# A change to a kernel

A Trainium2 kernel in Tile for eight cores. Each change is traced through the code before it is run; then its result is given, and at the end why.

## The reference

~~~python
import math
import jax, jax.numpy as jnp
from jax import lax
import numpy as np
D_MODEL = 2048
BATCH = 1
SEQ = 512
DEPTH = 1
GRID_W = 64
HEAD_DIM = 128
MIX_WIDTH = D_MODEL
NA_WIDTH = MIX_WIDTH // 2
DA_WIDTH = MIX_WIDTH - NA_WIDTH
NA_HEADS = NA_WIDTH // HEAD_DIM
DA_HEADS = DA_WIDTH // HEAD_DIM
DA_QK_DIM = HEAD_DIM // 2
NA_WIN_ROWS_MAX = 8
NA_WIN_COLS = 16
T5_BUCKETS = 32
T5_MAX_DIST = 128
D_FF = -(-8 * D_MODEL // (3 * 256)) * 256
Q_BLOCK = 128
EPS = 1e-6
PROJ_WIDTH = 3 * NA_WIDTH + 2 * DA_HEADS * 2 * DA_QK_DIM + DA_WIDTH
kernel_name = "hybrid_na_diffattn_adaln_block"
def rms_norm(x, g):
    xf = x.astype(jnp.float32)
    y = xf * lax.rsqrt(jnp.mean(xf * xf, axis=-1, keepdims=True) + EPS)
    return (y * g.astype(jnp.float32)).astype(x.dtype)
def neighbourhood_attention(q, k, v, rpb):
    B, S, H, dh = q.shape
    rows = S // GRID_W
    kr = min(NA_WIN_ROWS_MAX, rows)
    kc = NA_WIN_COLS
    qg = q.reshape(B, rows, GRID_W, H, dh)
    kg = k.reshape(B, rows, GRID_W, H, dh)
    vg = v.reshape(B, rows, GRID_W, H, dh)
    r = jnp.arange(rows)
    row_start = jnp.clip(r - kr // 2, 0, rows - kr)
    key_rows = row_start[:, None] + jnp.arange(kr)[None, :]
    k_band = kg[:, key_rows]
    v_band = vg[:, key_rows]
    cidx = jnp.arange(GRID_W)
    col_start = jnp.clip(cidx - kc // 2, 0, GRID_W - kc)
    in_win = (cidx[None, :] >= col_start[:, None]) & (cidx[None, :] < col_start[:, None] + kc)
    rel_r = key_rows - r[:, None] + NA_WIN_ROWS_MAX - 1
    rel_c = jnp.clip(cidx[None, :] - cidx[:, None], -(kc - 1), kc - 1) + NA_WIN_COLS - 1
    bias = rpb.astype(jnp.float32)[:, rel_r[:, None, :, None], rel_c[None, :, None, :]]
    s = jnp.einsum('brqhd,brjkhd->bhrqjk', qg, k_band).astype(jnp.float32) * (dh ** -0.5)
    s = s + bias[None]
    s = jnp.where(in_win[:, None, :], s, -jnp.inf)
    p = jax.nn.softmax(s.reshape(B, H, rows, GRID_W, kr * GRID_W), axis=-1)
    p = p.reshape(B, H, rows, GRID_W, kr, GRID_W).astype(v.dtype)
    o = jnp.einsum('bhrqjk,brjkhd->brqhd', p, v_band)
    return o.reshape(B, S, H * dh)
def t5_bucket(rel):
    nb = T5_BUCKETS // 2
    ret = jnp.where(rel > 0, nb, 0)
    n = jnp.abs(rel)
    max_exact = nb // 2
    nf = jnp.maximum(n, 1).astype(jnp.float32)
    large = max_exact + (jnp.log(nf / max_exact) / math.log(T5_MAX_DIST / max_exact)
                         * (nb - max_exact)).astype(jnp.int32)
    large = jnp.minimum(large, nb - 1)
    return ret + jnp.where(n < max_exact, n, large)
def differential_attention(q, k, v, t5_table, lam):
    B, S, H, _, dq = q.shape
    nblk = S // Q_BLOCK
    kpos = jnp.arange(S)
    q_blocks = jnp.moveaxis(q.reshape(B, nblk, Q_BLOCK, H, 2, dq), 1, 0)
    starts = jnp.arange(nblk) * Q_BLOCK
    table = t5_table.astype(jnp.float32)
    scale = dq ** -0.5
    def block_fn(args):
        qb, start = args
        qpos = start + jnp.arange(Q_BLOCK)
        bias = jnp.transpose(table[t5_bucket(kpos[None, :] - qpos[:, None])], (2, 0, 1))
        s = jnp.einsum('bqhmd,bkhmd->bhmqk', qb, k).astype(jnp.float32) * scale
        s = s + bias[None, :, None]
        p = jax.nn.softmax(s, axis=-1)
        a = (p[:, :, 0] - lam * p[:, :, 1]).astype(v.dtype)
        return jnp.einsum('bhqk,bkhd->bqhd', a, v)
    o = lax.map(block_fn, (q_blocks, starts))
    return jnp.moveaxis(o, 0, 1).reshape(B, S, H, v.shape[-1])
def setup_float32(seed: int = 0) -> dict:
    key = jax.random.key(0)
    ks = jax.random.split(key, 20)
    f32 = jnp.float32
    D = D_MODEL
    nrm = lambda k, shape, s: jax.random.normal(k, shape, f32) * s
    return {
        "x": nrm(ks[0], (BATCH, SEQ, D), 1.0),
        "c": nrm(ks[1], (BATCH, D), 1.0),
        "w_ada": nrm(ks[2], (DEPTH, D, 6 * D), 0.5 * D ** -0.5),
        "b_ada": nrm(ks[3], (DEPTH, 6 * D), 0.01),
        "norm1_g": 1.0 + nrm(ks[4], (DEPTH, D), 0.02),
        "w_in": nrm(ks[5], (DEPTH, D, PROJ_WIDTH), D ** -0.5),
        "na_rpb": nrm(ks[6], (DEPTH, NA_HEADS, 2 * NA_WIN_ROWS_MAX - 1, 2 * NA_WIN_COLS - 1), 0.5),
        "na_out_g": 1.0 + nrm(ks[7], (DEPTH, NA_WIDTH), 0.02),
        "da_lambda": nrm(ks[8], (DEPTH, 4, DA_QK_DIM), 0.1),
        "da_subln_g": 1.0 + nrm(ks[9], (DEPTH, HEAD_DIM), 0.02),
        "t5_table": nrm(ks[10], (T5_BUCKETS, DA_HEADS), 0.5),
        "w_out": nrm(ks[11], (DEPTH, MIX_WIDTH, D), MIX_WIDTH ** -0.5),
        "norm2_g": 1.0 + nrm(ks[12], (DEPTH, D), 0.02),
        "w_gate": nrm(ks[13], (DEPTH, D, D_FF), D ** -0.5),
        "w_up": nrm(ks[14], (DEPTH, D, D_FF), D ** -0.5),
        "w_down": nrm(ks[15], (DEPTH, D_FF, D), D_FF ** -0.5),
        "final_g": 1.0 + nrm(ks[16], (D,), 0.02),
    }
def reference_float32(x, c, w_ada, b_ada, norm1_g, w_in, na_rpb, na_out_g, da_lambda, da_subln_g,
              t5_table, w_out, norm2_g, w_gate, w_up, w_down, final_g):
    B, S, D = x.shape
    cs = jax.nn.silu(c)
    o1 = NA_WIDTH
    o2 = o1 + NA_WIDTH
    o3 = o2 + NA_WIDTH
    o4 = o3 + DA_HEADS * 2 * DA_QK_DIM
    o5 = o4 + DA_HEADS * 2 * DA_QK_DIM
    for layer in range(DEPTH):
        mod = cs @ w_ada[layer] + b_ada[layer]
        sh1, sc1, g1, sh2, sc2, g2 = jnp.split(mod, 6, axis=-1)
        h = rms_norm(x, norm1_g[layer]) * (1 + sc1[:, None]) + sh1[:, None]
        proj = h @ w_in[layer]
        na_q = proj[..., :o1].reshape(B, S, NA_HEADS, HEAD_DIM)
        na_k = proj[..., o1:o2].reshape(B, S, NA_HEADS, HEAD_DIM)
        na_v = proj[..., o2:o3].reshape(B, S, NA_HEADS, HEAD_DIM)
        da_q = proj[..., o3:o4].reshape(B, S, DA_HEADS, 2, DA_QK_DIM)
        da_k = proj[..., o4:o5].reshape(B, S, DA_HEADS, 2, DA_QK_DIM)
        da_v = proj[..., o5:].reshape(B, S, DA_HEADS, HEAD_DIM)
        na_o = rms_norm(neighbourhood_attention(na_q, na_k, na_v, na_rpb[layer]), na_out_g[layer])
        lam_init = 0.8 - 0.6 * math.exp(-0.3 * layer)
        lp = da_lambda[layer].astype(jnp.float32)
        lam = jnp.exp(jnp.sum(lp[0] * lp[1])) - jnp.exp(jnp.sum(lp[2] * lp[3])) + lam_init
        da_o = differential_attention(da_q, da_k, da_v, t5_table, lam)
        da_o = (rms_norm(da_o, da_subln_g[layer]) * (1.0 - lam_init)).reshape(B, S, DA_WIDTH)
        mix = jnp.concatenate([na_o, da_o], axis=-1) @ w_out[layer]
        x = x + g1[:, None] * mix
        h2 = rms_norm(x, norm2_g[layer]) * (1 + sc2[:, None]) + sh2[:, None]
        ff = (jax.nn.silu(h2 @ w_gate[layer]) * (h2 @ w_up[layer])) @ w_down[layer]
        x = x + g2[:, None] * ff
    return rms_norm(x, final_g)
_drawn_inputs = setup_float32
def setup_float32(seed=0):
    import zlib
    import numpy as np
    out = dict(_drawn_inputs(seed))
    spreads = {}
    factors = {'b_ada': 3.978,
     'norm1_g': 8.0,
     'na_out_g': 8.0,
     'da_lambda': 5.745,
     'da_subln_g': 8.0,
     't5_table': 2.825,
     'norm2_g': 8.0,
     'final_g': 2.906}
    for name, (base, spread) in spreads.items():
        noise = np.random.default_rng([zlib.crc32(name.encode()), seed]).standard_normal(out[name].shape)
        drawn = base * np.exp(spread * noise) if base else spread * noise
        out[name] = __import__('jax').numpy.asarray(drawn.astype(out[name].dtype))
    for name, factor in factors.items():
        out[name] = (out[name] * factor).astype(out[name].dtype)
    return out
def setup_inputs():
    return {k: jnp.asarray(v).astype(jnp.bfloat16) for k, v in setup_float32(0).items()}
def reference(**inputs):
    out = reference_float32(**{k: v.astype(jnp.float32) for k, v in inputs.items()})
    return jax.tree.map(lambda v: v.astype(jnp.bfloat16), out)
~~~

## The kernel

This version passes the check below. Parts that the changes do not touch are left out, as marked.

~~~python
import concourse.bass as bass
from concourse import mybir
BF = mybir.dt.bfloat16
HF = mybir.dt.float16
F32 = mybir.dt.float32
AF = mybir.ActivationFunctionType
OP = mybir.AluOpType
AX = mybir.AxisListType
EPS = 1e-6
NEG = -1.0e30
ALL = ("core_a", "core_b", "hbm")
T5_STARTS = [(-511, 15), (-90, 14), (-63, 13), (-45, 12), (-31, 11), (-22, 10), (-15, 9), (-11, 8),
             (-7, 7), (-6, 6), (-5, 5), (-4, 4), (-3, 3), (-2, 2), (-1, 1), (0, 0), (1, 17), (2, 18),
             (3, 19), (4, 20), (5, 21), (6, 22), (7, 23), (8, 24), (12, 25), (16, 26), (23, 27),
             (32, 28), (46, 29), (64, 30), (91, 31), (512, -1)]
def input_shard_spec():
    return {
        "x": (None, ALL, None),
        "na_rpb": (None, ALL, None, None),
        "na_out_g": (None, ALL),
        "t5_table": (None, ALL),
        "w_out": (None, None, ALL),
# ... lines 23 to 28 left out
def kernel(tc, ins, outs):
    nc = tc.nc
    V, S, G, T, Y = nc.vector, nc.scalar, nc.gpsimd, nc.tensor, nc.sync
# ... lines 32 to 34 left out
    def dep(a, b, sync=True):
        if not sync:
            return
        tc.add_manual_dep(a.ins, b.ins.name, mybir.DependencyInfo(
            mybir.DependencyClass.Sync if sync else mybir.DependencyClass.NoSync,
            mybir.DependencyReason.DATA), reason="order")
    queue = []
    def load(dst, src, depth=4, after=None):
        i = Y.dma_start(out=dst, in_=src)
        if len(queue) >= depth:
            dep(i, queue[-depth])
        if after is not None:
            dep(i, after)
        queue.append(i)
        return i
    PEo = tc.manual_schedule()
    with (tc.sbuf_pool(name="sb", bufs=1) as sb,
          tc.psum_pool(name="ps", bufs=1) as ps,
          tc.tile_pool(name="dr", bufs=1, space=bass.MemoryType.DRAM) as dr,
          PEo):
        NB = {"pj": 3, "sc": 2, "tr": 2, "mi": 1}
        def bank(shape, dt, name, tag="mi"):
            return ps.tile(shape, dt, name=name, tag=tag, bufs=NB[tag])
        MA = sb.tile([128, 8, 2], F32, name="MA")
        MB = sb.tile([128, 8, 2], F32, name="MB")
        M2 = sb.tile([128, 8, 4], F32, name="M2")
        ODA = sb.tile([128, 8, 512], BF, name="ODA", tag="r6", bufs=2)
        ONA = sb.tile([128, 8, 512], BF, name="ONA", tag="r6", bufs=2)
        SNA = sb.tile([128, 512], BF, name="SNA")
        X2R = sb.tile([128, 2, 8, 2, 256], BF, name="X2R", tag="r7", bufs=1)
        S2R = sb.tile([128, 2, 256], BF, name="S2R")
        XG = sb.tile([128, 8192], HF, name="XG", tag="r2", bufs=2)
        xo = sb.tile([64, 8, 256], BF, name="xo")
        arena = sb.tile([128, 12736], BF, name="arena", tag="r5", bufs=1)
        apos = [0]
        def at(n, dt=HF):
            o = apos[0]
            apos[0] += n
            assert apos[0] <= 12736
            return arena[:, o:o + n].bitcast(dt)
        with tc.collective(replica_groups=cores, sems=19, stream="one",
                           shared_outs=[MA[:], MB[:], M2[:], ODA[:], ONA[:], SNA[:], X2R[:], S2R[:], XG[:], xo[:]]) as c1:
            S.preload_act_table_set("natural_log_exp_and_others")
            epsc = sb.tile([128, 1], F32, name="epsc")
            V.memset(epsc[:], EPS)
            def rsqrt(dst, src, scale=1.0, bias=None, tmp=None):
                tmp = dst if tmp is None else tmp
                S.activation(tmp, src, AF.Ln, scale=scale, bias=epsc[:] if bias is None else bias)
                S.activation(dst, tmp, AF.Exp, scale=-0.5)
            def gather(cc, k, dst, src, pat="R p f -> S p R f"):
                inc = cc.remote_dma_broadcast_einops(dst, src, remote_sem=cc.sems[k], repeat=pat)
                cc.wait_inc(cc.sems[k], inc, acquire=[dst])
            xa = sb.tile([64, 2048], BF, name="xa", tag="ffa")
            xn = sb.tile([64, 2048], HF, name="xn", tag="ffb")
            xs = sb.tile([128, 16, 64], HF, name="xs", tag="k4")
            S.dma_start(out=xa[:], in_=ins["x"][0])
            cg = sb.tile([32, 128], BF, name="cg")
            S.dma_start(out=cg[0:16, :], in_=ins["c"][0].rearrange("(k p) -> k p", p=128))
            S.dma_start(out=cg[16:32, :], in_=ins["norm1_g"][0].rearrange("(k p) -> k p", p=128))
            trow = sb.tile([1, 32], BF, name="trow")
            S.dma_start(out=trow[:], in_=ins["t5_table"][:, :].rearrange("a b -> b a"))
            grow = sb.tile([4, 128], BF, name="grow")
            rp = sb.tile([15, 31], BF, name="rp")
# ... lines 98 to 100 left out
            brow = sb.tile([2, 256], BF, name="brow")
            brow2 = sb.tile([4, 256], BF, name="brow2")
            ad1 = [sb.tile([128, 16, 256], BF, name=f"ad1{s}", tag="r4", bufs=2) for s in range(2)]
            winv = ins["w_in"][0].rearrange("(k p) (s f) -> p k s f", p=128, s=6)
            wi = sb.tile([128, 16, 6, 128], BF, name="wi", tag="r1", bufs=1)
            def load_wi(k0, k1, segs, after=None):
                i = 3 - segs[0]
                if k1 - k0 == 2:
                    for k in range(k0, k1):
                        load(wi[:, k, segs[0]:segs[0] + 3, :], winv[:, k, i:i + 3, bass.ds(pid * 128, 128)],
                             after=after if k == k0 else None)
                else:
                    for z in range(3):
                        load(wi[:, k0:k1, segs[0] + z, :], winv[:, k0:k1, i + z, bass.ds(pid * 128, 128)],
                             after=after if z == 0 else None)
            def load_ad1(s, h, after=None):
                load(ad1[s][:, 8 * h:8 * h + 8], wav[:, 8 * h:8 * h + 8, bass.ds(poff + 1024 * s, 256)], after=after)
# ... lines 118 to 124 left out
            onesb = sb.tile([128, 128], BF, name="onesb")
            V.memset(onesb[:], 1.0)
            ident = sb.tile([128, 128], BF, name="ident")
            G.affine_select(out=ident[:], in_=onesb[:], pattern=[[-1, 128]], compare_op=OP.is_equal, fill=0.0,
                            base=0, channel_multiplier=1)
            id16 = sb.tile([128, 128], HF, name="id16")
# ... lines 131 to 133 left out
            flip = sb.tile([128, 128], BF, name="flip")
            G.affine_select(out=flip[:], in_=onesb[:], pattern=[[1, 128]], compare_op=OP.is_equal, fill=0.0,
                            base=-127, channel_multiplier=1)
            onef = sb.tile([128, 1], F32, name="onef")
            V.memset(onef[:], 1.0)
            rows_ = {}
            PB = sb.tile([15, 48], BF, name="PB")
            V.memset(PB[:], NEG)
            def rowsum(k, dst, sq_, n, nm, perm=None):
                pr = bank([128, n], F32, "pr" + nm, "tr")
                for j in range(len(sq_)):
                    T.matmul(pr[:], lhsT=onesb[:], rhs=sq_[j], start=(j == 0), stop=(j == len(sq_) - 1))
                row = sb.tile([1, n], BF, name="row" + nm, tag="row", bufs=1)
                if perm is None:
                    rows_[nm] = S.copy(out=row[:], in_=pr[0:1])
                else:
                    o_, i_ = row[:].rearrange("p (r h c) -> p r h c", r=8, h=8), pr[0:1].rearrange("p (h r c) -> p r h c", r=8, h=8)
                    V.tensor_copy(out=o_[:, 0:4], in_=i_[:, 0:4])
                    S.copy(out=o_[:, 4:8], in_=i_[:, 4:8])
                gather(c1, k, dst, row[:], "R p f -> S (R p) f")
            def spread(nm, rows, n):
                pb_ = bank([128, n], F32, "pb" + nm, "tr")
                T.matmul(pb_[:], lhsT=onesb[:], rhs=rows, start=True, stop=True)
                return pb_
            def gemv(dst, w, c0, k0=0, k1=16):
                for k in range(k0, k1):
                    T.matmul(dst, lhsT=w[:, k, c0:c0 + 128], rhs=cs[:, k:k + 1], start=(k == 0), stop=(k == 15))
            Fd = dr.tile([1, 1024], BF, name="Fd")
            Pd = dr.tile([15, 48], BF, name="Pd")
            EB = dr.tile([16, 15, 32], BF, name="EB")
            EA = dr.tile([2, 8, 15, 16], BF, name="EA")
# ... lines 165 to 167 left out
            BX = at(384, BF)
            BB, BA = BX[:, 0:256], BX[:, 256:384]
# ... lines 170 to 187 left out
            a1 = sb.tile([128, 16], F32, name="a1")
            def mod1(s):
                M = (MA, MB)[s]
                pm = bank([128, 2], F32, f"pm{s}")
                for h in range(2):
                    gemv(pm[:, h:h + 1], ad1[s], 128 * h)
                mp = sb.tile([128, 2], F32, name=f"mp{s}")
                mps[s] = V.tensor_tensor(out=mp[:], in0=pm[:], in1=bc1[:, :, s], op=OP.add)
                gather(c1, s, M[:], mp[:])
            PIECES = ((0, 4), (4, 8), (8, 12), (12, 16))
            def modulate(s):
                M = (MA, MB)[s]
                mod_gain(s)
                for k in range(8):
                    kt = 8 * s + k
                    sh = M[:, k // 2, (k % 2):(k % 2) + 1]
                    i_ = XG[:, 2048 * (kt // 4):2048 * (kt // 4) + 2048].rearrange("p (r k t) -> p k r t", r=8, k=4)[:, kt % 4]
                    o_ = xT[:, kt].rearrange("p (r t) -> p r t", r=8)
                    if k % 3 == 2:
                        S.activation(o_, i_, AF.Identity, scale=a1[:, kt:kt + 1], bias=sh)
                    else:
                        V.tensor_scalar(out=o_, in0=i_, scalar1=a1[:, kt:kt + 1], scalar2=sh, op0=OP.mult, op1=OP.add)
            def mod_gain(s):
                M = (MA, MB)[s]
                V.scalar_tensor_tensor(out=a1[:, 8 * s:8 * s + 8], in0=M[:, 4:8, :].rearrange("p a b -> p (a b)"), scalar=1.0,
                                       in1=gn1[:, 8 * s:8 * s + 8], op0=OP.add, op1=OP.mult)
            xT = sb.tile([128, 16, 512], HF, name="xT", tag="r3", bufs=1)
            ms = sb.tile([64, 2], F32, name="ms")
            rx = sb.tile([64, 1], F32, name="rx")
            CA = 1024
            def x_tp(p, tag):
                k0, k1 = p
                pt = bank([128, k1 - k0, 64], HF, f"pt{k0}", tag)
                for k in range(k0, k1):
                    T.transpose(pt[:, k - k0], xn[:, 128 * k:128 * k + 128], id16[0:64, 0:64])
                return pt
            def x_send(i):
                k0, k1 = PIECES[i]
                gather(c1, 14 + i, XG[:, 2048 * i:2048 * i + 2048].rearrange("p (r f) -> p r f", r=8),
                       xs[:, k0:k1].rearrange("p k t -> p (k t)"))
            def warm(n, nm):
                pw = bank([128, 512], F32, "pw" + nm)
                for _ in range(n):
                    T.matmul(pw[:], lhsT=onesb[:], rhs=onesb[:].rearrange("p (o f) -> p o f", o=1).to_broadcast([128, 4, 128]),
                             start=True, stop=True)
            warm(3, "0")
            S.activation(xn[:, 0:CA], xa[:, 0:CA], AF.Square, scale=2048.0 ** -0.5, accum_out=ms[:, 0:1])
            V.tensor_tensor_reduce(out=xn[:, CA:2048], in0=xa[:, CA:2048], in1=xa[:, CA:2048],
                                   scale=1.0 / 2048, scalar=EPS, op0=OP.mult, op1=OP.add, accum_out=ms[:, 1:2])
            pc = bank([128, 32], BF, "pc")
            T.transpose(pc[:], cg[:], ident[0:32, 0:32])
            ec = sb.tile([128, 16], F32, name="ec")
            S.activation(ec[:], pc[:, 0:16], AF.Exp, scale=-1.0)
            rsqrt(rx[:], ms[:, 0:1], bias=ms[:, 1:2])
            V.tensor_scalar(out=ec[:], in0=ec[:], scalar1=1.0, scalar2=None, op0=OP.add)
            V.reciprocal(out=ec[:], in_=ec[:])
            cs = sb.tile([128, 16], HF, name="cs")
            V.tensor_tensor(out=cs[:], in0=pc[:, 0:16], in1=ec[:], op=OP.mult)
            gn1 = sb.tile([128, 16], F32, name="gn1")
            V.tensor_copy(out=gn1[:], in_=pc[:, 16:32])
            for h in range(2):
                V.tensor_scalar(out=xn[:, 512 * h:512 * h + 512], in0=xa[:, 512 * h:512 * h + 512], scalar1=rx[:], scalar2=None,
                                op0=OP.mult)
            S.activation(xn[:, 1024:2048], xa[:, 1024:2048], AF.Copy, scale=rx[:])
            xp = [x_tp((0, 4), "tr"), x_tp((4, 8), "tr")]
            xev = V.tensor_copy(out=xs[:, 0:4], in_=xp[0][:])
            Fr = sb.tile([1, 1024], BF, name="Fr", tag="row", bufs=1)
            def fr(a, b):
                for (s0, bk), (s1, _) in list(zip(T5_STARTS[:-1], T5_STARTS[1:]))[a:b]:
                    G.tensor_copy(out=Fr[:, s0 + 511:s1 + 511], in_=trow[:, bk:bk + 1].to_broadcast([1, s1 - s0]))
# ... lines 258 to 266 left out
            bc1 = sb.tile([128, 2, 2], F32, name="bc1")
# ... lines 268 to 270 left out
            tables(0)
            xp.append(x_tp((8, 16), "sc"))
            warm(4, "2")
            V.tensor_copy(out=xs[:, 8:16], in_=xp[2][:])
            x_send(2)
# ... lines 276 to 285 left out
            lamt = sb.tile([128, 4, 64], BF, name="lamt")
# ... lines 287 to 295 left out
            ad2 = [sb.tile([128, 16, 512], BF, name="ad2a", tag="ffa"), sb.tile([128, 16, 256], BF, name="ad2b", tag="ffb")]
            def load_ad2(t, j, s):
                for h in range(2):
                    load(t[:, 8 * h:8 * h + 8, 256 * j:256 * j + 256], wav[:, 8 * h:8 * h + 8, bass.ds(pid * 256 + 2048 * s, 256)])
# ... lines 300 to 305 left out
            def dk(k0, k1):
                for k in range(k0, k1):
                    T.matmul(pqd[:], lhsT=wi[:, k, 0], rhs=hT[:, k], start=(k == 0), stop=(k == 15))
                    T.matmul(pkd[:], lhsT=wi[:, k, 1], rhs=hT[:, k], start=(k == 0), stop=(k == 15))
                    for t in range(4):
                        T.matmul(pvd[:, t], lhsT=hT[:, k, 128 * t:128 * t + 128], rhs=wi[:, k, 2], start=(k == 0 and t == 0),
                                 stop=(k == 15), skip_group_check=True)
            modulate(0)
            dk(0, 4)
            mod1(1)
            tables(2)
            x_send(3)
            dk(4, 8)
            modulate(1)
            tables(3)
            wo = sb.tile([128, 16, 256], BF, name="wo", tag="r4", bufs=2)
            wov = ins["w_out"][0].rearrange("(k p) f -> p k f", p=128)
            for h in (1, 0):
                load(wo[:, 8 * h:8 * h + 8], wov[:, 8 * h:8 * h + 8])
            gu = [sb.tile([128, 5, 1408], BF, name=f"gu{q}", tag="r2", bufs=2) for q in range(2)]
            gu.append(sb.tile([128, 6, 1408], BF, name="gu2", tag="r1", bufs=1))
            wgv = ins["w_gate"][0].rearrange("(k p) f -> p k f", p=128)
            wuv = ins["w_up"][0].rearrange("(k p) f -> p k f", p=128)
            def load_gu(q, k0, n, depth):
                k = 5 * q + k0
                load(gu[q][:, k0:k0 + n, 0:704], wgv[:, k:k + n], depth, rows_.get("x0", rows_.get("xo0")))
                load(gu[q][:, k0:k0 + n, 704:1408], wuv[:, k:k + n], depth)
            load_gu(0, 0, 2, 4)
            load_gu(0, 2, 1, 4)
            G.tensor_copy(out=BB.rearrange("p (h r c) -> p h r c", r=8, c=8), in_=tB.rearrange("p r (h c) -> p h r c", c=8))
            G.tensor_copy(out=BA.rearrange("p (h r c) -> p h r c", r=8, c=8), in_=tA.rearrange("p r (h c) -> p h r c", c=8))
            inc = c1.remote_dma_broadcast_einops(xo[:], xa[:], remote_sem=c1.sems[18], rearrange="R p (S f) -> S p R f")
            c1.wait_inc(c1.sems[18], inc, acquire=[xo[:]])
            lm = sb.tile([128, 2, 64], F32, name="lm", tag="f1", bufs=3)
            lr = sb.tile([128, 2], F32, name="lr")
            V.tensor_tensor(out=lm[:], in0=lamt[:, 0:4:2], in1=lamt[:, 1:4:2], op=OP.mult)
            V.tensor_reduce(out=lr[:], in_=lm[:], axis=AX.X, op=OP.add)
            le = sb.tile([128, 2], F32, name="le")
            S.activation(le[:], lr[:], AF.Exp)
            nlam = sb.tile([128, 1], F32, name="nlam")
            V.scalar_tensor_tensor(out=nlam[:], in0=le[:, 1:2], scalar=0.2, in1=le[:, 0:1], op0=OP.subtract, op1=OP.subtract)
            qd = at(1024).rearrange("p (a b) -> p a b", a=2)
            G.memset(qd[64:128, 0], 0.0)
            G.memset(qd[0:64, 1], 0.0)
            def unflip(t, c0, c1, e):
                pf = bank([128, c1 - c0], F32, f"pf{c0}", "tr")
                T.matmul(pf[:], lhsT=flip[:], rhs=t[:, c0:c1], start=True, stop=True)
                if e is V:
                    V.tensor_copy(out=t[:, c0:c1], in_=pf[:])
                else:
                    S.copy(out=t[:, c0:c1], in_=pf[:])
            dk(8, 12)
            unflip(W5, 0, 448, V)
# ... lines 359 to 370 left out
            gcol = sb.tile([128, 4], F32, name="gcol")
            bc2 = sb.tile([128, 2, 4], F32, name="bc2")
            g08 = sb.tile([128, 1], F32, name="g08")
            def gcols():
                V.tensor_copy(out=gcol[:], in_=pg[:, 0:4])
                V.tensor_copy(out=bc2[:], in_=pg[:, 4:12].rearrange("p (h s) -> p h s", h=2))
                V.tensor_scalar(out=g08[:], in0=gcol[:, 3:4], scalar1=0.8, scalar2=None, op0=OP.mult)
# ... lines 378 to 380 left out
            od = sb.tile([128, 512], BF, name="od")
            nmx = sb.tile([128, 4, 2], F32, name="nmx")
            sm = sb.tile([128, 4, 2], F32, name="sm")
            def bias_max(s_, b, m):
                V.tensor_tensor_reduce(out=s_, in0=s_, in1=b, scale=-1.0, scalar=3.0e38, op0=OP.add, op1=OP.min, accum_out=m)
            def da_scores(qt):
                for m in range(2):
                    s_ = bank([128, 512], F32, f"sd{qt}{m}", "sc")
                    T.matmul(s_[:], lhsT=qd[:, m, 128 * qt:128 * qt + 128], rhs=kd, start=True, stop=True)
                    bias_max(s_[:], W5[:, 384 - 128 * qt:896 - 128 * qt], nmx[:, qt, m:m + 1])
                    S.activation(pbuf[m][qt % 2], s_[:], AF.Exp, scale=-1.0, bias=nmx[:, qt, m:m + 1], accum_out=sm[:, qt, m:m + 1])
            def da_diag(qt):
                d = dg[qt % 2]
                V.reciprocal(out=sm[:, qt], in_=sm[:, qt])
                V.tensor_scalar(out=d[:, 0], in0=id16[:], scalar1=sm[:, qt, 0:1], scalar2=None, op0=OP.mult)
                V.tensor_scalar(out=d[:, 1], in0=id16[:], scalar1=nlam[:], scalar2=sm[:, qt, 1:2], op0=OP.mult, op1=OP.mult)
# ... lines 397 to 410 left out
            ssd = sb.tile([128, 4], F32, name="ssd")
            mi = bank([128, 512], F32, "mi")
            pm2 = mi[:, 384:390]
            pos, ots = {}, {}
            def da_out(qt):
                po = mi[:, 128 * (qt % 3):128 * (qt % 3) + 128]
                for k in range(4):
                    T.matmul(po, lhsT=aT[:, k, 128 * qt:128 * qt + 128], rhs=vd[:, k], start=(k == 0), stop=(k == 3),
                             skip_group_check=True)
                pos[qt] = po
            def da_sq(qt):
                S.activation(obuf[qt % 2], pos[qt], AF.Square, scale=128.0 ** -0.5, accum_out=ssd[:, qt:qt + 1])
                rsqrt(ssd[:, qt:qt + 1], ssd[:, qt:qt + 1])
            def da_fin(qt):
                ob = obuf[qt % 2]
                V.tensor_scalar(out=ob, in0=pos[qt], scalar1=ssd[:, qt:qt + 1], scalar2=None, op0=OP.mult)
            def da_tr(qt):
                ob = obuf[qt % 2]
                pt = bank([128, 128], HF, f"pto{qt}", "tr")
                T.transpose(pt[:], ob, id16[:])
                ots[qt] = pt
            def da_ev(qt):
                pt = ots[qt]
                V.tensor_scalar(out=od[:, 128 * qt:128 * qt + 128], in0=pt[:], scalar1=g08[:, 0:1], scalar2=None, op0=OP.mult)
            g1c = sb.tile([128, 2], F32, name="g1c")
            m2p = sb.tile([128, 4], F32, name="m2p")
            xTo = sb.tile([128, 2, 512], BF, name="xTo")
            mq = [(n, z) for n in (4, 5, 0, 1, 2, 3) for z in range(2)]
            def mod2(cnt):
                for _ in range(cnt):
                    n, z = mq.pop(0)
                    i, h = n // 2, n % 2
                    a, j = ((0, 0), (0, 1), (1, 0))[i]
                    gemv(pm2[:, n:n + 1], ad2[a], 256 * j + 128 * h, 8 * z, 8 * z + 8)
            def mod2_done():
                V.scalar_tensor_tensor(out=m2p[:, 0:2], in0=pm2[:, 2:4], scalar=1.0, in1=bc2[:, :, 2], op0=OP.add, op1=OP.add)
                V.tensor_tensor(out=m2p[:, 0:2], in0=m2p[:, 0:2], in1=gcol[:, 0:2], op=OP.mult)
                V.tensor_tensor(out=m2p[:, 2:4], in0=pm2[:, 4:6], in1=bc2[:, :, 1], op=OP.add)
            pqn, pkn = bank([128, 512], F32, "pqn", "pj"), bank([128, 512], F32, "pkn", "pj")
            pvn = bank([128, 512], F32, "pvn", "pj")
            kn_ = [0]
            def nk(n, which="qkv"):
                for k in range(kn_[0], kn_[0] + n):
                    for p, s, c in ((pqn, 3, "q"), (pkn, 4, "k"), (pvn, 5, "v")):
                        if c in which:
                            T.matmul(p[:], lhsT=wi[:, k, s], rhs=hT[:, k], start=(k == 0), stop=(k == 15))
                if "v" in which:
                    kn_[0] += n
            S.copy(out=vd, in_=pvd[:])
            qn = qd[:, 0]
            kn = at(512)
            vn = at(512).rearrange("p (a b) -> p a b", a=4)
            vnT = at(512)
            def na_scores(j):
                s_ = sns[j]
                if j == 0:
                    T.matmul(s_[0:64, 0:128], lhsT=qn[:, 0:64], rhs=kn[:, 0:128], start=True, stop=True)
                    T.matmul(s_[64:128, 0:128], lhsT=qn[:, 448:512], rhs=kn[:, 384:512], start=True, stop=True)
                else:
                    T.matmul(s_[:], lhsT=qn[:, 128 * j - 64:128 * j + 64], rhs=kn[:, 128 * j - 128:128 * j + 128],
                             start=True, stop=True, skip_group_check=True)
# ... lines 472 to 474 left out
            for qt in range(4):
                da_diag(qt)
                if qt == 3:
                    V.tensor_copy(out=kn.rearrange("p (h r c) -> p h r c", h=8, r=8),
                                  in_=pkn[:].rearrange("p (r h c) -> p h r c", r=8, h=8))
                if qt > 0:
                    da_fin(qt - 1)
                if qt == 3:
                    S.activation(qn.rearrange("p (h r c) -> p h r c", h=8, r=8),
                                 pqn[:].rearrange("p (r h c) -> p h r c", r=8, h=8), AF.Copy, scale=128.0 ** -0.5)
                da_mix(qt)
                if 0 < qt < 3:
                    da_tr(qt - 1)
                    da_ev(qt - 1)
                if qt == 2:
                    gather(c1, 3, ODA[:, :, 0:256], od[:, 0:256])
                if qt < 3:
                    da_scores(qt + 1)
                    nk(1)
                    da_out(qt)
                    da_sq(qt)
                    if qt < 2:
                        nk(3)
                    else:
                        nk(3, "qk")
            sns = [bank([128, 256], F32, f"sn{j}", ("sc", "sc", "pj", "pj")[j]) for j in range(4)]
            for j in range(4):
                na_scores(j)
            nk(3, "v")
            mod2(2)
            da_out(3)
            nmn = sb.tile([128, 4], F32, name="nmn")
            smn = sb.tile([128, 4], F32, name="smn")
            wd = [sb.tile([128, 11, 256], BF, name=f"wd{q}", tag=("r4" if q < 2 else "r6"), bufs=2) for q in range(4)]
            wdv = ins["w_down"][0]
            def load_wd(q):
                for R in (2 * q, 2 * q + 1):
                    z = R % 2
                    load(wd[q][:, 5 * z:5 * z + 5], wdv[704 * R:704 * R + 640].rearrange("(i p) f -> p i f", p=128))
                    load(wd[q][64 * z:64 * z + 64, 10], wdv[704 * R + 640:704 * R + 704])
            pnb = [at(256) for _ in range(4)]
            pTn = [at(256).rearrange("p (a b) -> p a b", a=2) for _ in range(4)]
            dgn = [at(128) for _ in range(4)]
            def na_max(j):
                w = 128 if j == 0 else 256
                bias_max(sns[j][:, 0:w], BA if j == 0 else BB, nmn[:, j:j + 1])
            def na_exp(j):
                w = 128 if j == 0 else 256
                s_ = sns[j]
                S.activation(pnb[j][:, 0:w], s_[:, 0:w], AF.Exp, scale=-1.0, bias=nmn[:, j:j + 1], accum_out=smn[:, j:j + 1])
            def na_diag(j):
                V.reciprocal(out=smn[:, j:j + 2], in_=smn[:, j:j + 2])
                for z in (j, j + 1):
                    V.tensor_scalar(out=dgn[z], in0=id16[:], scalar1=smn[:, z:z + 1], scalar2=None, op0=OP.mult)
            def na_mix(j):
                w = 128 if j == 0 else 256
                pt = bank([128, 2, 128], F32, f"ptn{j}", ("tr", "sc", "sc", "tr")[j])
                for b in range(w // 128):
                    T.matmul(pt[:, b], lhsT=pnb[j][:, 128 * b:128 * b + 128], rhs=dgn[j], start=True, stop=True)
                if j % 2 == 0:
                    V.tensor_copy(out=pTn[j][:, 0:w // 128], in_=pt[:, 0:w // 128])
                else:
                    S.copy(out=pTn[j][:, 0:w // 128], in_=pt[:, 0:w // 128])
            sqn = sb.tile([128, 512], BF, name="sqn", tag="sq", bufs=2)
            def na_out(j):
                pT = pTn[j]
                if j == 0:
                    T.matmul(pon[:, 0:64], lhsT=vn[:, 0], rhs=pT[:, 0, 0:64], start=True, stop=True)
                    T.matmul(pon[:, 448:512], lhsT=vn[:, 3], rhs=pT[:, 0, 64:128], start=True, stop=True)
                else:
                    for b in range(2):
                        T.matmul(pon[:, 128 * j - 64:128 * j + 64], lhsT=vn[:, j - 1 + b], rhs=pT[:, b],
                                 start=(b == 0), stop=(b == 1))
            xos = {}
            def xown_pe(j):
                pt = bank([128, 8, 64], BF, f"pxo{j}", "sc")
                for R in range(8):
                    T.transpose(pt[:, R], xo[:, R, 128 * j:128 * j + 128], ident[0:64, 0:64])
                xos[j] = pt
            def xown_ev(j):
                pt = xos[j]
                rows_[f"xo{j}"] = V.tensor_copy(out=xTo[:, j], in_=pt[:].rearrange("p a b -> p (a b)"))
            base = sb.tile([128, 2, 512], F32, name="base", tag="k4")
            pmd = {}
            def da_bmm(th, j, n=8):
                if (th, j) not in pmd:
                    pmd[th, j] = [bank([128, 256], F32, f"pmd{th}{j}", "pj"), 0]
                pd, r0 = pmd[th, j]
                for R in range(r0, r0 + n):
                    T.matmul(pd[:], lhsT=wo[:, 8 + R, 128 * j:128 * j + 128], rhs=ODA[:, R, 256 * th:256 * th + 256],
                             start=(R == 0), stop=(R == 7))
                pmd[th, j][1] += n
            def da_bev(th, j):
                V.scalar_tensor_tensor(out=base[:, j, 256 * th:256 * th + 256], in0=pmd[th, j][0][:], scalar=g1c[:, j:j + 1],
                                       in1=xTo[:, j, 256 * th:256 * th + 256], op0=OP.mult, op1=OP.add)
            na_max(0)
            na_max(1)
            na_max(2)
            na_max(3)
            for j in range(4):
                na_exp(j)
            S.copy(out=vnT.rearrange("p (h r c) -> p h r c", h=8, r=8), in_=pvn[:].rearrange("p (r h c) -> p h r c", r=8, h=8))
            na_diag(0)
            da_bmm(0, 0, 2)
            na_mix(0)
            na_mix(1)
            na_diag(2)
            da_bmm(0, 0, 2)
            pvt = bank([128, 4, 128], HF, "pvt", "tr")
            for b in range(4):
                T.transpose(pvt[:, b], vnT[:, 128 * b:128 * b + 128], id16[:])
            S.copy(out=vn, in_=pvt[:])
            na_mix(2)
            na_mix(3)
            da_bmm(0, 0, 4)
            pon = bank([128, 512], F32, "pon", "pj")
            na_out(0)
            na_out(1)
            na_out(2)
            na_out(3)
            da_sq(3)
            onp = sb.tile([128, 512], BF, name="onp")
            pn_nat = pon[:].rearrange("p (h r c) -> p r h c", h=8, r=8)
            on_nat = onp[:].rearrange("p (r h c) -> p r h c", r=8, h=8)
            V.tensor_scalar(out=on_nat[:, 0:4], in0=pn_nat[:, 0:4], scalar1=gcol[:, 2:3], scalar2=None, op0=OP.mult)
            gather(c1, 5, ONA[:, :, 0:256], onp[:, 0:256])
            da_fin(3)
            S.activation(sqn[:], pon[:], AF.Square)
            S.activation(on_nat[:, 4:8], pn_nat[:, 4:8], AF.Copy, scale=gcol[:, 2:3])
            da_bmm(0, 1)
            pto = bank([128, 2, 128], HF, "pto23", "tr")
            for h in range(2):
                T.transpose(pto[:, h], obuf[h], id16[:])
            V.tensor_scalar(out=od[:, 256:512], in0=pto[:].rearrange("p a b -> p (a b)"), scalar1=g08[:, 0:1], scalar2=None,
                            op0=OP.mult)
            rowsum(7, SNA[0:8], [sqn[:]], 512, "n", True)
            gather(c1, 4, ODA[:, :, 256:512], od[:, 256:512])
            gather(c1, 6, ONA[:, :, 256:512], onp[:, 256:512])
            mod2(6)
            V.tensor_tensor(out=g1c[:], in0=pm2[:, 0:2], in1=bc2[:, :, 0], op=OP.add)
            xown_pe(0)
            xown_ev(0)
            da_bev(0, 0)
            xown_pe(1)
            xown_ev(1)
            da_bev(0, 1)
            x2p = sb.tile([128, 2, 2, 256], BF, name="x2p")
            sqx = [sb.tile([128, 2, 256], BF, name=f"sqx{th}", tag="sq", bufs=2) for th in range(2)]
            x2ps, xg = {}, {}
            def na_proj(th, j, r0=0, r1=8):
                if r0 == 0:
                    x2ps[th, j] = bank([128, 256], F32, f"pmn{th}{j}", "pj")
                pd = x2ps[th, j]
                for R in range(r0, r1):
                    T.matmul(pd[:], lhsT=wo[:, R, 128 * j:128 * j + 128], rhs=ONA[:, R, 256 * th:256 * th + 256],
                             start=(R == 0), stop=(R == 7))
            def x2_mul(th, j):
                t_ = sb.tile([128, 256], F32, name=f"tm{th}{j}", tag="f1", bufs=3)
                V.scalar_tensor_tensor(out=t_[:], in0=x2ps[th, j][:], scalar=g1c[:, j:j + 1],
                                       in1=rn[:, 256 * th:256 * th + 256], op0=OP.mult, op1=OP.mult)
                xg[th, j] = t_
            def x2_add(th, j):
                V.tensor_tensor(out=x2p[:, th, j], in0=xg[th, j][:], in1=base[:, j, 256 * th:256 * th + 256], op=OP.add)
            def x2_sq(th, j):
                S.activation(sqx[th][:, j], x2p[:, th, j], AF.Square)
            def x2_send(th, j):
                gather(c1, 8 + 2 * th + j, X2R[:, th, :, j], x2p[:, th, j])
            def x2_sums(th):
                rowsum(12 + th, S2R[0:8, th], [sqx[th][:, 0], sqx[th][:, 1]], 256, f"x{th}")
            na_proj(0, 0, 0, 4)
            rn = sb.tile([128, 512], F32, name="rn")
            pbn = spread("n", SNA[:], 512)
            for th in range(2):
                z = slice(256 * th, 256 * th + 256)
                rsqrt(rn[:, z], pbn[:, z], scale=1.0 / 1024)
            na_proj(0, 0, 4, 8)
            x2_mul(0, 0)
            x2_add(0, 0)
            x2_send(0, 0)
            x2_sq(0, 0)
            na_proj(0, 1)
            x2_mul(0, 1)
            x2_add(0, 1)
            V.tensor_tensor(out=sqx[0][:, 1], in0=x2p[:, 0, 1], in1=x2p[:, 0, 1], op=OP.mult)
            mod2(4)
            mod2_done()
            gather(c1, 2, M2[:], m2p[:])
            da_bmm(1, 0, 6)
            x2_sums(0)
            da_bmm(1, 0, 2)
            da_bev(1, 0)
            x2_send(0, 1)
            da_bmm(1, 1)
            da_bev(1, 1)
            na_proj(1, 0, 0, 4)
            load_gu(0, 4, 1, 4)
            load_gu(0, 3, 1, 4)
            load_gu(1, 0, 2, 4)
            load_gu(1, 2, 3, 4)
            load_gu(2, 0, 2, 3)
            load_gu(2, 2, 2, 3)
            load_gu(2, 4, 2, 3)
            r2s = [sb.tile([128, 256], HF, name=f"r2b{th}") for th in range(2)]
            def norm2(th):
                pb_ = spread(f"x{th}", S2R[:, th], 256)
                t_ = sb.tile([128, 256], F32, name=f"ln{th}", tag="f1", bufs=3)
                rsqrt(r2s[th][:], pb_[:], scale=1.0 / 2048, tmp=t_[:])
            h2 = sb.tile([128, 16, 512], BF, name="h2", tag="r3", bufs=1)
            KO = [0, 2, 1, 4, 3, 6, 5, 8, 7, 9, 10, 12, 11, 13, 14, 15]
            hts = {}
            def h2_tt(th, k):
                t_ = sb.tile([128, 256], BF, name=f"ht{th}{k}", tag="ht", bufs=3)
                V.tensor_tensor(out=t_[:], in0=X2R[:, th, k // 2, k % 2], in1=r2s[th][:], op=OP.mult)
                hts[k] = t_
            def h2_mod(th, k):
                o_ = h2[:, k, 256 * th:256 * th + 256]
                sc_, bi_ = M2[:, k // 2, k % 2:k % 2 + 1], M2[:, k // 2, 2 + k % 2:3 + k % 2]
                if (k // 2) % 2 == 1:
                    S.activation(o_, hts[k][:], AF.Identity, scale=sc_, bias=bi_)
                else:
                    V.tensor_scalar(out=o_, in0=hts[k][:], scalar1=sc_, scalar2=bi_, op0=OP.mult, op1=OP.add)
            def make_h2(th, i0=0, i1=16):
                for k in KO[i0:i1]:
                    h2_tt(th, k)
                    h2_mod(th, k)
            norm2(0)
            na_proj(1, 0, 4, 8)
            x2_mul(1, 0)
            x2_add(1, 0)
            na_proj(1, 1)
            h2_tt(0, 0)
            h2_tt(0, 2)
            h2_mod(0, 0)
            h2_mod(0, 2)
            x2_mul(1, 1)
            for k in (1, 4):
                h2_tt(0, k)
                h2_mod(0, k)
            x2_add(1, 1)
            for k in KO[4:8]:
                h2_tt(0, k)
                h2_mod(0, k)
            g2b = sb.tile([128, 256], BF, name="g2b")
            sdum = sb.tile([128, 1], F32, name="sdum")
            make_h2(0, 8, 16)
            gu5 = sb.tile([128, 16, 128], BF, name="gu5", tag="k4")
            def gu5_copy(q):
                n = gu[q].shape[1]
                for z in range(2):
                    rows_["gu5"] = G.tensor_copy(out=gu5[:, 5 * q:5 * q + n, 64 * z:64 * z + 64], in_=gu[q][:, :, 640 + 704 * z:704 + 704 * z])
            for j in range(2):
                x2_sq(1, j)
            def mm(pt, th, i, k):
                w = gu[min(k // 5, 2)][:, k - 5 * min(k // 5, 2)]
                r = h2[:, k, 256 * th:256 * th + 256]
                if i < 5:
                    a = T.matmul(pt[:, 0], lhsT=w[:, 128 * i:128 * i + 128], rhs=r, start=(k == KO[0]), stop=(k == KO[-1]))
                    b = T.matmul(pt[:, 1], lhsT=w[:, 704 + 128 * i:832 + 128 * i], rhs=r, start=False, stop=(k == KO[-1]),
                                 skip_group_check=True)
                    if k == KO[0]:
                        dep(b, a, False)
                else:
                    T.matmul(pt[:, 0], lhsT=gu5[:, k], rhs=r,
                             start=(k == KO[0]), stop=(k == KO[-1]))
            pts = [bank([128, 2, 256], F32, f"gu0{i}", ("pj", "pj", "pj", "sc")[i]) for i in range(4)]
            for k in KO:
                for i in range(4):
# ... lines 742 to 745 left out
                if k == 5:
# ... lines 747 to 752 left out
                    ad2c = sb.tile([128, 16, 256], BF, name="ad2c", tag="r4", bufs=2)
                    for h in range(2):
                        load(ad2c[:, 8 * h:8 * h + 8], wav[:, 8 * h:8 * h + 8, bass.ds(pid * 256 + 2048 * 5, 256)], 4, rows_["gu5"] if h == 0 else None)
                    gfb = sb.tile([128, 256], BF, name="gfb")
# ... lines 757 to 760 left out
        FFa = [sb.tile([128, 4, 8, 256], BF, name="FFa0", tag="ffa")]
        FFb = [sb.tile([128, 17, 256], BF, name="FFb0", tag="ffb")]
        FF1 = sb.tile([128, 49, 256], BF, name="FF1", tag="r5", bufs=1)
        FFa.append(FF1[:, 0:32].rearrange("p (i r) f -> p i r f", i=4))
        FFb.append(FF1[:, 32:49])
        with tc.collective(replica_groups=cores, sems=12, stream="one", shared_outs=[FFa[0][:], FFb[0][:], FF1[:]]) as c2:
            def finish_ff(cc, k, pt, th, i):
                n = 128 if i < 5 else 64
                s_ = sb.tile([128, 256], BF, name=f"sl{th}{i}", tag="sl", bufs=2)
                S.activation(s_[0:n], pt[0:n, 0], AF.Silu)
                f_ = sb.tile([128, 256], BF, name=f"fp{th}{i}", tag="fp", bufs=4)
                if i < 5:
                    V.tensor_tensor(out=f_[:], in0=s_[:], in1=pt[:, 1], op=OP.mult)
                    gather(cc, k, FFa[th][:, i] if i < 4 else FFb[th][:, 0:8], f_[:])
                else:
                    u_ = sb.tile([64, 256], F32, name=f"u{th}", tag="f1", bufs=3)
# ... lines 777 to 782 left out
            def gu_mm(th, i, hook=None):
                pt = bank([128, 2, 256], F32, f"gu{th}{i}", "pj" if (th, i) in ((0, 5), (1, 0), (1, 1), (1, 3), (1, 5)) else "sc")
                for n, k in enumerate(KO):
                    if n == 8 and hook is not None:
                        hook()
                    mm(pt, th, i, k)
                return pt
            def rest(th, i):
                finish_ff(c2, 6 * th + i, gu_mm(th, i), th, i)
            def second():
                for i in range(4):
                    make_h2(1, 4 * i, 4 * i + 4)
                    finish_ff(c2, i, pts[i], 0, i)
# ... lines 796 to 801 left out
            g2c = sb.tile([128, 2], F32, name="g2c")
            V.tensor_tensor(out=g2c[:], in0=pgc[:], in1=bc2[:, :, 3], op=OP.add)
            g2d = sb.tile([128, 2, 128], HF, name="g2d")
# ... lines 805 to 815 left out
        FINS = sb.tile([128, 4136], F32, name="FIN", tag="r7", bufs=1)
        FIN = FINS[:, 0:3096].rearrange("p (t r f) -> p t r f", t=3, r=8)
        FIN3 = [FINS[:, 3096 + 520 * h:3616 + 520 * h].rearrange("p (r f) -> p r f", r=8) for h in range(2)]
        ot = sb.tile([128, 4, 2048], BF, name="ot", tag="r3", bufs=1)
        S.preload_act_table_set("natural_log_exp_and_others")
        with tc.collective(replica_groups=cores, sems=5, stream="one", shared_outs=[FINS[:]]) as c3:
            def down(pd, t, c0, c1):
                th, o = t // 2, 128 * (t % 2)
                n = 0
                for i in range(5):
                    for R in range(8):
                        a = FFa[th][:, i, R, o:o + 128] if i < 4 else FFb[th][:, R, o:o + 128]
                        T.matmul(pd, lhsT=a, rhs=wd[R // 2][:, 5 * (R % 2) + i, c0:c1], start=(n == 0), stop=False)
                        n += 1
                for j in range(c0 // 128, c1 // 128):
                    T.matmul(pd[:, 128 * j - c0:128 * j + 128 - c0], lhsT=x2p[:, th, j, o:o + 128], rhs=ident[:],
                             start=False, stop=False, skip_group_check=True)
                for q in range(4):
                    T.matmul(pd, lhsT=FFb[th][:, 9 + 2 * q, o:o + 128], rhs=wd[q][:, 10, c0:c1], start=False, stop=(q == 3))
            def x3_send(pd, t, c0, c1, dst, k):
                n = c1 - c0
                nm = f"{t}{c0}"
                t_ = sb.tile([128, n], F32, name="t1" + nm, tag="f1", bufs=3)
                fp = sb.tile([128, n // 2 + 1], F32, name="fin" + nm, tag="fin", bufs=2)
                i = V.tensor_tensor(out=fp[:, 0:n // 2].bitcast(BF), in0=pd, in1=gfb[:, c0:c1], op=OP.mult)
                S.activation(t_[:], pd, AF.Square, accum_out=fp[:, n // 2:n // 2 + 1])
                gather(c3, k, dst, fp[:], "R p f -> S p R f")
                return i
            def row_scale(t, sums):
                ss = sb.tile([128, 2], F32, name=f"ss{t}")
                for h, v in enumerate(sums):
                    V.tensor_reduce(out=ss[:, h:h + 1], in_=v, axis=AX.XY, op=OP.add)
                rf = sb.tile([128, 1], F32, name=f"rf{t}")
                if len(sums) == 2:
                    V.tensor_tensor(out=ss[:, 0:1], in0=ss[:, 0:1], in1=ss[:, 1:2], op=OP.add)
                rsqrt(rf[:], ss[:, 0:1], scale=1.0 / 2048)
                return rf
            def full(t):
                pd = bank([128, 256], F32, f"pdn{t}", "pj")
                down(pd[:], t, 0, 256)
                return x3_send(pd[:], t, 0, 256, FIN[:, t], t)
            def half(h):
                pd = bank([128, 128], F32, f"pdn3{h}", "pj")
                down(pd[:], 3, 128 * h, 128 * h + 128)
                return x3_send(pd[:], 3, 128 * h, 128 * h + 128, FIN3[h], 3 + h)
            def norm(t):
                rf = row_scale(t, [FIN[:, t, :, 128:129]])
                V.tensor_scalar(out=ot[:, t].rearrange("p (r f) -> p r f", f=256),
                                in0=FIN[:, t, :, 0:128].bitcast(BF), scalar1=rf[:, 0:1], scalar2=None, op0=OP.mult)
            def store(t):
                return Y.dma_start(out=out[128 * t:128 * t + 128, :], in_=ot[:, t])
# ... lines 867 to 884 left out
~~~

## The check

Each version is built for the chip and then run in the instruction-level simulator with its race detector on. The run must end, and the outputs must be finite and agree with the reference within bounds. A version can fail by a data race, a semaphore race, a deadlock, NaN or inf, wrong values, a read of memory that it has not written, or a refusal by the build. The simulator fills memory that was never written with NaN and refuses most reads of bytes that still belong to an earlier tile. Tile gives a tile its slot at its first write; tiles of one tag take their slots in the order in which the code first writes them, while other ready work may be reordered; a deadlock over slots is found when the kernel is built.

## Change 1, to the kernel above

~~~diff
--- before.py
+++ after.py
@@ -330,7 +330,7 @@
                 k = 5 * q + k0
                 load(gu[q][:, k0:k0 + n, 0:704], wgv[:, k:k + n], depth, rows_.get("x0", rows_.get("xo0")))
                 load(gu[q][:, k0:k0 + n, 704:1408], wuv[:, k:k + n], depth)
-            load_gu(0, 0, 2, 4)
+            load_gu(0, 0, 1, 4)
             load_gu(0, 2, 1, 4)
             G.tensor_copy(out=BB.rearrange("p (h r c) -> p h r c", r=8, c=8), in_=tB.rearrange("p r (h c) -> p h r c", c=8))
             G.tensor_copy(out=BA.rearrange("p (h r c) -> p h r c", r=8, c=8), in_=tA.rearrange("p r (h c) -> p h r c", c=8))
@@ -435,7 +435,7 @@
             g1c = sb.tile([128, 2], F32, name="g1c")
             m2p = sb.tile([128, 4], F32, name="m2p")
             xTo = sb.tile([128, 2, 512], BF, name="xTo")
-            mq = [(n, z) for n in (4, 5, 0, 1, 2, 3) for z in range(2)]
+            mq = [(n, z) for n in (0, 1, 2, 3, 4, 5) for z in range(2)]
             def mod2(cnt):
                 for _ in range(cnt):
                     n, z = mq.pop(0)
@@ -497,6 +497,7 @@
                         nk(3)
                     else:
                         nk(3, "qk")
+            mod2(1)
             sns = [bank([128, 256], F32, f"sn{j}", ("sc", "sc", "pj", "pj")[j]) for j in range(4)]
             for j in range(4):
                 na_scores(j)
@@ -580,10 +581,12 @@
             na_mix(1)
             na_diag(2)
             da_bmm(0, 0, 2)
+            mod2(1)
             pvt = bank([128, 4, 128], HF, "pvt", "tr")
             for b in range(4):
                 T.transpose(pvt[:, b], vnT[:, 128 * b:128 * b + 128], id16[:])
             S.copy(out=vn, in_=pvt[:])
+            mod2(1)
             na_mix(2)
             na_mix(3)
             da_bmm(0, 0, 4)
@@ -610,7 +613,9 @@
             rowsum(7, SNA[0:8], [sqn[:]], 512, "n", True)
             gather(c1, 4, ODA[:, :, 256:512], od[:, 256:512])
             gather(c1, 6, ONA[:, :, 256:512], onp[:, 256:512])
-            mod2(6)
+            mod2(7)
+            mod2_done()
+            gather(c1, 2, M2[:], m2p[:])
             V.tensor_tensor(out=g1c[:], in0=pm2[:, 0:2], in1=bc2[:, :, 0], op=OP.add)
             xown_pe(0)
             xown_ev(0)
@@ -641,6 +646,7 @@
                 gather(c1, 8 + 2 * th + j, X2R[:, th, :, j], x2p[:, th, j])
             def x2_sums(th):
                 rowsum(12 + th, S2R[0:8, th], [sqx[th][:, 0], sqx[th][:, 1]], 256, f"x{th}")
+            load_gu(0, 1, 1, 4)
             na_proj(0, 0, 0, 4)
             rn = sb.tile([128, 512], F32, name="rn")
             pbn = spread("n", SNA[:], 512)
@@ -656,9 +662,6 @@
             x2_mul(0, 1)
             x2_add(0, 1)
             V.tensor_tensor(out=sqx[0][:, 1], in0=x2p[:, 0, 1], in1=x2p[:, 0, 1], op=OP.mult)
-            mod2(4)
-            mod2_done()
-            gather(c1, 2, M2[:], m2p[:])
             da_bmm(1, 0, 6)
             x2_sums(0)
             da_bmm(1, 0, 2)
@@ -700,12 +703,12 @@
             norm2(0)
             na_proj(1, 0, 4, 8)
             x2_mul(1, 0)
-            x2_add(1, 0)
             na_proj(1, 1)
             h2_tt(0, 0)
+            h2_mod(0, 0)
             h2_tt(0, 2)
-            h2_mod(0, 0)
             h2_mod(0, 2)
+            x2_add(1, 0)
             x2_mul(1, 1)
             for k in (1, 4):
                 h2_tt(0, k)
~~~

### Trace

1. The diff, hunk by hunk.
 - a) `load_gu(0, 0, 1, 4)`: the early load brings k=0 only of `gu[0]` (tag r2).
 - b) `mq` now runs n = 0..5, each with z = 0, 1.
 - c) `mod2(1)` before `sns`: PE writes to `pm2 = mi[:, 384:390]`, tag "mi", one bank.
 - d) `mod2(1)` before `pvt` and another before `na_mix(2)`.
 - e) `mod2(6)` becomes `mod2(7)`, with `mod2_done()` and `gather(c1, 2, ...)` moved here.
 - f) `load_gu(0, 1, 1, 4)` before `na_proj(0, 0, 0, 4)`.
 - g) The old `mod2(4)`, `mod2_done` and gather are removed.
 - h) `h2_mod(0, 0)` is earlier and `x2_add(1, 0)` later.

2. Loads. Is every k of `gu[0]` still filled? Early: k=0 (0,0,1) and k=2 (0,2,1). Later: k=1 from f, then `load_gu(0, 4, 1, 4)` and `load_gu(0, 3, 1, 4)`. That is 0..4, each once, before `mm` and `gu5_copy` read them. The load in f takes `after=rows_["xo0"]`, set by `xown_ev(0)` earlier in the text, so the dependency points backwards. Closed.

3. Count of `mod2` pieces. The queue holds 12. Calls are 1, 2, 1, 1, 7, which total 12, so `mq.pop(0)` never pops from an empty list. Closed.

4. Order of pieces by call:
 - `mod2(1)` after the qt loop: (0,0).
 - `mod2(2)` after `nk(3, "v")`: (0,1), (1,0).
 - `da_out(3)`.
 - `mod2(1)` before `pvt`: (1,1).
 - `mod2(1)` before `na_mix(2)`: (2,0).
 - `mod2(7)`: (2,1), (3,0), (3,1), (4,0), (4,1), (5,0), (5,1).
 A piece (n,0) runs k=0..7 with `start=(k == 0)`; (n,1) runs k=8..15 with start False. So accumulation group n stays open between its two pieces.

5. Does another start=True matmul hit the mi bank inside an open group?
 - n=0: between (0,0) and (0,1) lie `na_scores`, in tags sc and pj, and `nk`, in `pvn` (pj). Neither is in mi. Closed.
 - n=2: between (2,0) and (2,1) lie `na_mix` (sc, tr), `da_bmm` (pj), `pon` (pj), `pto` and the rowsum (tr). None is in mi. Closed.
 - n=1: between (1,0) and (1,1) lies `da_out(3)`. Its output is `po = mi[:, 128 * (qt % 3):...]`, columns 0:128 of the same tile, 512 fp32, one 2 KiB bank. At k=0 it has `start=(k == 0)` true and writes all 128 partitions.

6. What that start does. The Trainium skill's PSUM page says that a first matmul clears the written bits over the whole 2 KiB bank in the quadrants it writes, leaving the data. All four quadrants are covered. Column 385 (n=1) holds the sum for k=0..7 but its bit is now clear. The next matmul there is (1,1) at k=8, start False: with the bit clear it overwrites. k=9..15 then add. `pm2[:, 1]` ends as the sum over k=8..15 only. `skip_group_check=True` on `da_out` silences a check and restores no bits.

7. Could the order on the tensor engine differ? The skill's TensorE page says matmuls start and complete in program order. All of these write one tile's bank, and the text order is (1,0), `da_out(3)`, (1,1). In the code before, `mod2(2)` did (4,0) and (4,1), closing n=4 before `da_out(3)`; the inserted single piece shifted the pairing.

8. Reach of the error. `g1c = pm2[:, 0:2] + bc2[:, :, 0]` takes column 1, so g1 for the second 128 of this core's 256 channels lacks half of its 2048-term product. It multiplies mix in `da_bev(th, 1)` and `x2_mul(th, 1)`. `na_out_g` and `da_subln_g` are scaled by 8, so mix is several units in size; the missing half of g1 is of the order of 0.2. The residual x is off by about a unit in half the channels on every core. Finite, far from rounding.

9. Remaining places. `mod2_done` reads columns 2:6 after (5,1), with `gcol` and `bc2` made before by `gcols`. `gather(c1, 2, ...)` keeps its own semaphore and is called once. `pos[3]` data at columns 0:128 survive later starts, since only bits are cleared, and `da_sq(3)` and `da_fin(3)` read it. The call lines that load `ad2` are partly left out, so their timing is not judged.

10. Hunk h. `h2_mod(0, 0)` reads M2, whose gather is now earlier. `x2_add(1, 0)` still precedes `x2_mul(1, 1)` and the later `x2_sq(1, 0)`. "ht" has 3 slots and "f1" has 3; tm11 takes the slot of tm01, already read by `x2_add(0, 1)`. Closed.

11. Weighing. One fault is certain on every schedule: the group of n=1 is split by `da_out(3)`, losing half of a g1 column. Nothing met earlier was found. No race arises, because one engine does all the writes in order. A group check by the builder on (1,1) cannot be ruled out, but no printed line shows one. Forecast: finite, wrong outputs.

Verdict before the run: it gives wrong values (chance of passing: 3 in 100).

### Result

The version gave wrong values.

~~~text
AssertionError: relative error 6.142833e-01 > 2e-2
assert 0.6142833174397676 < 0.02
~~~

## Trying a fix

Steps 5 and 6 already give the fault: `da_out(3)` splits group n=1 of `pm2`, so g1 loses half a sum, hence error 0.614 against the bound 0.02. The repair must issue piece (1,0) after `da_out(3)`, leaving only closed groups before it.

~~~diff
--- before.py
+++ after.py
@@ -503,6 +503,7 @@
                 na_scores(j)
             nk(3, "v")
-            mod2(2)
+            mod2(1)
             da_out(3)
+            mod2(1)
             nmn = sb.tile([128, 4], F32, name="nmn")
             smn = sb.tile([128, 4], F32, name="smn")
~~~

Piece (0,1) closes n=0 before `da_out(3)`; (1,0) follows it and (1,1) comes before `pvt`, with only tr, sc and pj banks written between. The count stays 1+1+1+1+1+7=12. Later starts clear bits, not the data of `pos[3]`. No tile, load or semaphore moves, so a new deadlock is unlikely; a second value fault hidden behind 0.614 is the remaining risk. Chance of passing: 93 in 100.

The patched version passed the check.

The run confirms that closing group n=1 on one side of `da_out(3)` is enough for the check; the patched version was not run on a chip. Issuing (1,1) before `da_out(3)` as well would also keep the group whole (not run), so moving (1,0) after it is one repair and not the only one. The patch cures the fault and adds no wait. It gives up one early piece: (1,0) is now issued after `da_out(3)`. No other group is split in the printed order. No run tested the load and `h2_mod` hunks alone, so they are not proven singly.

## Why change 1 failed

The rule is on the Trainium skill's PSUM page: a start clears the written bits of the whole bank in each quadrant it touches, so a group left open there loses what it had summed. Before the change, `mod2` was called only with even counts. Each call therefore took whole columns, and no start of `da_out` could fall between two halves. By the skill's measurement trn2 behaves the same way and raises no error, so a chip would give wrong values too (not run).

The trace in hindsight. The forecast was right, and by the right cause. Steps 4 to 6 decided it, and they hold. Step 11 left open whether the builder would object to the split group; the result settles it, since the version built and ran to the comparison. The size in step 8 was an estimate; the first run confirms only that the error is large. Step 9 set the timing of the `ad2` loads aside as left out, and nothing rested on it. The patched version changes only where (1,0) stands and passes, so no second fault that the check can see was hidden behind the first.

To carry over. When a change moves pieces of a PSUM accumulation that share a bank with other groups, list the pieces in issue order and check that no other start=True matmul, and no transpose, into that bank and quadrant falls between a group's first and last piece.
